# A change to a kernel

A Trainium2 kernel in raw Bass. Each change is traced through the code before it is run; then its result is given, and at the end why.

## The inputs

From the reference program:

~~~python
D_MODEL = 1024
BATCH = 1
SEQ = 512
DEPTH = 2
N_MIXERS = 2
N_ATTN_LAYERS = (DEPTH + 1) // 2
N_RWKV_LAYERS = DEPTH // 2
HEAD_DIM = 64
N_HEADS = D_MODEL // HEAD_DIM
N_META = 16
BLOCK = 128
D_FF = ((-(-8 * D_MODEL // 3)) + 255) // 256 * 256
DECAY_LORA = max(32, int(round(1.8 * D_MODEL ** 0.5 / 32)) * 32)
AAA_LORA = max(32, int(round(1.8 * D_MODEL ** 0.5 / 32)) * 32)
MV_LORA = max(32, int(round(1.3 * D_MODEL ** 0.5 / 32)) * 32)
GATE_LORA = max(32, int(round(0.6 * D_MODEL ** 0.8 / 32)) * 32)
RMS_EPS = 1e-6
GN_EPS = 64e-5
L2_EPS = 1e-12
kernel_name = 'hybrid_stickbreak_rwkv7_block'
_drawn_inputs = setup_inputs
def setup_inputs(seed: int = 0) -> dict:
    key = jax.random.key(seed)
    ks = jax.random.split(key, 32)
    D, H, N, F = D_MODEL, N_HEADS, HEAD_DIM, D_FF
    NA, NR = N_ATTN_LAYERS, N_RWKV_LAYERS
    def nrm(k, shape, scale):
        return jax.random.normal(k, shape, jnp.float32) * scale
    return {
        'x': nrm(ks[0], (BATCH, SEQ, D), 1.0),
        'meta_tokens': nrm(ks[1], (N_META, D), 1.0),
        'attn_norm': 1.0 + nrm(ks[2], (NA, D), 0.05),
        'w_qkv': nrm(ks[3], (NA, D, 3 * D), D ** -0.5),
        'w_o_attn': nrm(ks[4], (NA, D, D), D ** -0.5),
        'rwkv_norm': 1.0 + nrm(ks[5], (NR, D), 0.05),
        'rwkv_mu': jax.random.uniform(ks[6], (NR, 6, D), jnp.float32),
        'w_rkv': nrm(ks[7], (NR, 3, D, D), D ** -0.5),
        'w_o_rwkv': nrm(ks[8], (NR, D, D), D ** -0.5),
        'w0': jax.random.uniform(ks[9], (NR, D), jnp.float32, minval=-6.5, maxval=-1.5),
        'w1': nrm(ks[10], (NR, D, DECAY_LORA), D ** -0.5),
        'w2': nrm(ks[11], (NR, DECAY_LORA, D), DECAY_LORA ** -0.5),
        'a0': nrm(ks[12], (NR, D), 0.1),
        'a1': nrm(ks[13], (NR, D, AAA_LORA), D ** -0.5),
        'a2': nrm(ks[14], (NR, AAA_LORA, D), AAA_LORA ** -0.5),
        'v0': 1.0 + nrm(ks[15], (NR, D), 0.1),
        'v1': nrm(ks[16], (NR, D, MV_LORA), D ** -0.5),
        'v2': nrm(ks[17], (NR, MV_LORA, D), MV_LORA ** -0.5),
        'g1': nrm(ks[18], (NR, D, GATE_LORA), D ** -0.5),
        'g2': nrm(ks[19], (NR, GATE_LORA, D), GATE_LORA ** -0.5),
        'k_k': 0.85 + nrm(ks[20], (NR, D), 0.05),
        'k_a': 1.0 + nrm(ks[21], (NR, D), 0.05),
        'r_k': nrm(ks[22], (NR, H, N), 0.1),
        'ln_x_w': 1.0 + nrm(ks[23], (NR, D), 0.05),
        'ln_x_b': nrm(ks[24], (NR, D), 0.01),
        'ffn_norm': 1.0 + nrm(ks[25], (DEPTH, D), 0.05),
        'w_ffn_in': nrm(ks[26], (DEPTH, D, 2 * F), D ** -0.5),
        'w_ffn_out': nrm(ks[27], (DEPTH, F, D), F ** -0.5),
        'final_norm': 1.0 + nrm(ks[28], (D,), 0.05),
    }
def setup_inputs(seed=0):
    import zlib
    import numpy as np
    out = dict(_drawn_inputs(seed))
    spreads = {}
    factors = {'w1': 2.951,
     'w2': 2.902,
     'a0': 3.776,
     'v0': 72.452,
     'k_k': 2.712,
     'ln_x_w': 2.853,
     'ln_x_b': 8.0,
     'v1': 2.739,
     'v2': 2.753}
    for name, (base, spread) in spreads.items():
        noise = np.random.default_rng([zlib.crc32(name.encode()), seed]).standard_normal(out[name].shape)
        drawn = base * np.exp(spread * noise) if base else spread * noise
        out[name] = jnp.asarray(drawn.astype(out[name].dtype))
    for name, factor in factors.items():
        out[name] = (out[name] * factor).astype(out[name].dtype)
    return out
~~~

## The kernel

This version passes the check below. Parts that the changes do not touch are left out, as marked.

~~~python
import math
import concourse.bass as bass
from concourse import mybir
from concourse.alu_op_type import AluOpType as ALU
from contextlib import ExitStack
F32 = mybir.dt.float32
F32R = mybir.dt.float32r
ACT = mybir.ActivationFunctionType
ds = bass.ds
P = 128
D = 1024
T = 528
META = 16
SEQ = T - META
KT = D // P
HALF = T // 2
# ... lines 17 to 19 left out
H = 16
# ... lines 21 to 25 left out
C = 64
CHUNKS = -(-T // C)
TP = CHUNKS * C
# ... lines 29 to 48 left out
def setup(nc, d, ctx):
# ... lines 50 to 52 left out
    k.sb = lambda name, shape, dt=F32: ctx.enter_context(nc.sbuf_tensor(name, shape, dt))
# ... lines 54 to 57 left out
    k.heads, k.incl, k.strict, k.eye = (
        k.sb(n, [P, P if n == "heads" else C]) for n in ("heads", "incl", "strict", "eye"))
# ... lines 60 to 68 left out
    k.psg = ctx.enter_context(nc.psum_tensor("psg", [P, 4, 512], F32))
    k.psx = ctx.enter_context(nc.psum_tensor("psx", [P, 4, 512], F32))
# ... lines 71 to 84 left out
def vcol(k, name, which=0):
# ... lines 86 to 88 left out
    rows, _, cols = src.shape
# ... lines 90 to 112 left out
    k.t0, k.half = t0, (T - t0) // 2
# ... lines 114 to 123 left out
PAIRS = H // 2
# ... lines 125 to 129 left out
class Attention:
# ... lines 131 to 152 left out
        b.rows = area.tile("rows", [P, 2, P])
# ... lines 154 to 195 left out
    def scalar(self, act):
        k, d, b, nc = self.k, self.d, self.b, self.k.nc
        gain = vcol(k, 'attn_norm')
        for n, (name, which) in enumerate(VECTORS):
# ... lines 200 to 251 left out
        for p in range(PAIRS):
            last = p == PAIRS - 1
# ... lines 254 to 279 left out
    def vector(self, dve):
# ... lines 281 to 289 left out
        def evict(i, c):
            cols = slice(c * HALF, c * HALF + HALF)
            ps = self.banks(i)[c]
            if c == 0:
                dve.wait_ge(self.half_d.h, i + 1)
            else:
                dve.wait_ge(k.unit_done[i % 2].h, i // 2 + 1)
            freed = self.half_r if c == 0 else k.psum_free[i % 2]
            p, which = i // 3, i % 3
            if which == 0:
                nc.vector.scalar_tensor_tensor(b.q[:, cols], ps, HD ** -0.5, k.rstd[:, cols], ALU.mult,
                                               ALU.mult).then_inc(freed.h, 1)
            elif which == 1:
                nc.vector.tensor_tensor(b.kk[:, cols], ps, k.rstd[:, cols], ALU.mult).then_inc(freed.h, 1)
            else:
                if p and c == 0:
                    dve.wait_ge(self.v_saved.h, 16 * p)
                nc.vector.tensor_tensor(b.v[:, cols], ps, k.rstd[:, cols], ALU.mult).then_inc(freed.h, 1)
# ... lines 308 to 358 left out
        for p in range(PAIRS):
            last = p == PAIRS - 1
# ... lines 361 to 444 left out
    def tensor(self, pe, out):
        k, b, nc = self.k, self.b, self.k.nc
        mm = nc.tensor.matmul
# ... lines 448 to 464 left out
        def half(i, c, tiles=range(KT)):
# ... lines 466 to 472 left out
        def z(p):
# ... lines 474 to 486 left out
            for hp, ps in enumerate((k.psg, k.psx)):
                for bank, col, width, key, t0 in PIECES[:3]:
                    skip = t0 - key * P
                    size = min(width, P - skip)
# ... lines 491 to 517 left out
        def turn_v(p):
            self.wait_freed(pe, 3 * p + 2)
            pe.wait_ge(self.att_r.h, 4 * p + 2)
            for g in range(5):
                size = P if g < 4 else META
# ... lines 523 to 614 left out
    for half in range(2):
        w_in, w_out = d['w_ffn_in'][n], d['w_ffn_out'][n]
        out.append(Gemm(columns(w_in, (0, KT), lambda i, j, half=half: j * FT + half * FHALF + i), KT, FHALF,
                        fresh=fresh and half == 0))
# ... lines 619 to 635 left out
    for c, (at, size) in enumerate(spans):
# ... lines 637 to 644 left out
class Mlp:
    def __init__(self, k, n, wo, stages, nxt, first):
        self.k, self.n, self.nxt, self.tail, self.first = k, n, nxt, n == 1, first
        self.u0 = 2 * k.bodies
        self.spans = [(0, HALF), (HALF, HALF)] if n == 0 else [(META, SEQ)]
        self.t0 = self.spans[0][0]
        self.size = self.spans[0][1]
        self.gain = vcol(k, 'ffn_norm', n)
        self.srcs = [(wo.src(m // 2, m % 2), KT) for m in range(KT)]
        for half in range(2):
# ... lines 655 to 684 left out
    def wait_done(self, eng, i):
        u = self.u0 + i
        eng.wait_ge(self.k.unit_done[u % 2].h, u // 2 + 1)
# ... lines 688 to 690 left out
    def freed(self, i):
        return self.k.psum_free[(self.u0 + i) % 2].h
# ... lines 693 to 723 left out
        for half in range(2):
# ... lines 725 to 741 left out
    def vector(self, dve, b):
# ... lines 743 to 760 left out
        def low(m):
            dve.wait_ge(self.xh_r.h, m + 1)
            nc.vector.scalar_tensor_tensor(b.x_lo[:, m, self.t0:T], k.res[:, m, self.t0:T], self.gain(m),
                                           b.x_hi[:, m, self.t0:T].bitcast(F32), ALU.mult,
                                           ALU.subtract).then_inc(self.xl_r.h, 1)
        def residual(i, m):
            self.wait_done(dve, i)
            if self.n == 0 and i == 0:
                row = k.res[:, m, :]
                nc.vector.tensor_tensor(row[:, 0:HALF], row[:, 0:HALF], self.bank(i, 0), ALU.add)
                nc.vector.tensor_tensor(row[:, HALF:T], row[:, HALF:T], self.bank(i, 1), ALU.add).then_inc(self.freed(i), 1)
                return
            if self.n == 0 and i == 1:
                row = self.cols(k.res[:, m, :])
                nc.vector.tensor_tensor(row, row, k.psx[:, 0:2, 0:HALF], ALU.add).then_inc(self.freed(i), 1)
                return
            row = self.cols(k.res[:, m, :])
            nc.vector.tensor_tensor(row, row, self.psum(i % 2), ALU.add).then_inc(self.freed(i), 1)
        def residual_half(i, m, c):
            self.wait_done(dve, i)
            row = k.res[:, m, c * HALF:c * HALF + HALF]
            nc.vector.tensor_tensor(row, row, self.bank(i, c), ALU.add).then_inc(self.freed(i), 1)
# ... lines 783 to 813 left out
        for half in range(2):
            for r in range(FHALF):
# ... lines 816 to 819 left out
                nc.vector.tensor_tensor(self.cols(b.gate), self.psum(0), self.cols(k.rstd), ALU.mult)\
                    .then_inc(self.freed(g), 1)
# ... lines 822 to 828 left out
                nc.vector.tensor_tensor(self.cols(b.up), self.psum(1), self.cols(k.rstd), ALU.mult)\
                    .then_inc(self.freed(g + 1), 1)
# ... lines 831 to 836 left out
                if r == FHALF - 1:
                    dve.wait_ge(self.mh_r.h, c + 1)
                    nc.vector.tensor_tensor(b.mid_lo[:, r, self.t0:T], b.up[:, self.t0:T],
                                            b.mid_hi[:, r, self.t0:T].bitcast(F32), ALU.subtract).then_inc(self.ml_r.h, 1)
# ... lines 841 to 858 left out
    def tail_scalar(self, act, b):
        k, nc = self.k, self.k.nc
        nc.scalar.preload_act_table_set("natural_log_exp_and_others")
        for m in range(KT):
# ... lines 863 to 868 left out
            if m == 4:
                act.wait_ge(self.turned.h, 1)
                for g in range(GROUPS):
                    nc.scalar.activation(b.tok[:, g, 0:D // 2], k.psx[:, g, :], ACT.Copy).then_inc(self.copied.h, 1)
# ... lines 873 to 883 left out
        k, nc, first = self.k, self.k.nc, self.nxt
# ... lines 885 to 958 left out
    def gpsimd(self, pool, b):
# ... lines 960 to 965 left out
        for half in range(2):
            for r in range(FHALF - 1):
                c = half * FHALF + r
                pool.wait_ge(self.mh_r.h, c + 1)
                nc.gpsimd.tensor_tensor(b.mid_lo[:, r, self.t0:T], b.up[:, self.t0:T],
                                        b.mid_hi[:, r, self.t0:T].bitcast(F32), ALU.subtract).then_inc(self.ml_r.h, 1)
    def tensor(self, pe, b):
# ... lines 973 to 978 left out
        def products(i, rows, x_hi, x_lo, count, spans=None):
# ... lines 980 to 986 left out
        for half in range(2):
# ... lines 988 to 1008 left out
            for m in range(2 * KT if halved else KT):
                i = self.out_unit(half, m)
                u = begin(i)
                spans = [m // KT] if halved else range(len(self.spans))
# ... lines 1013 to 1034 left out
        k, (at, size) = self.k, self.spans[c]
# ... lines 1036 to 1042 left out
        k, first = self.k, self.first
# ... lines 1044 to 1083 left out
    mids, rows = Area(k.nc, r.base + 4 * arr, r.put_base), Area(k.nc, r.base + 2 * arr, r.base + 3 * arr)
# ... lines 1085 to 1090 left out
    def at(name, shape, offset, dt=F32):
# ... lines 1092 to 1121 left out
    for n, (first, second, rank) in LORA.items():
# ... lines 1123 to 1128 left out
    for n, which in (('r', 0), ('k', 1), ('v_big', 2)):
# ... lines 1130 to 1136 left out
class Area:
    def __init__(self, nc, at, end):
        self.nc, self.at, self.end = nc, at, end
    def tile(self, name, shape, dt=F32):
        size = 4
        for n in shape[1:]:
            size *= n
        at = -(-self.at // 32) * 32
        assert at + size <= self.end, name
        self.at = at + size
# ... lines 1147 to 1151 left out
R_UNITS = (23, 25, 26, 27, 28, 29, 30, 31)
FRONT_UNITS = 32
MIX_V, MIX_W, MIX_K, MIX_G, MIX_A, MIX_R = (KT * n for n in range(6))
class Front:
    def __init__(self, k, d, r, mus, lora, u0):
        self.k, self.d, self.r, self.u0 = k, d, r, u0
# ... lines 1158 to 1161 left out
        for first, second, name in ((V1, V2, 'v'), (W1, W2, 'w'), (A1, A2, 'a')):
# ... lines 1163 to 1179 left out
    def dest(self, n):
# ... lines 1181 to 1184 left out
        return r.b_hi[:, m, :], low[:, m, PAD:TP]
    def wait_done(self, eng, i):
        u = self.u0 + i
        eng.wait_ge(self.k.unit_done[u % 2].h, u // 2 + 1)
    def wait_freed(self, eng, i):
        u = self.u0 + i
# ... lines 1191 to 1196 stand in the diff
        eng.wait_ge((self.odd_r if m % 2 else self.even_r).h, c * KT // 2 + m // 2 + 1)
    def cols(self, c, skip=0):
        return slice(c * HALF + skip, c * HALF + HALF + skip)
    def normalize_half(self, dve, m, c):
# ... lines 1201 to 1203 left out
        k.nc.vector.scalar_tensor_tensor(r.xn[:, m, self.cols(c, 1)], k.res[:, m, self.cols(c)], vcol(k, 'rwkv_norm')(m),
                                         k.rstd[:, self.cols(c)], ALU.mult, ALU.mult).then_inc(self.xn_r.h, 1)
    def part_half(self, act, m, c):
# ... lines 1207 to 1209 left out
        self.k.nc.scalar.activation(self.r.tmp[m][:, self.cols(c)], self.r.xn[:, m, self.cols(c, 1)], ACT.Copy,
                                    scale=self.r.omu[:, self.omu[0], m:m + 1]).then_inc(self.part_r.h, 1)
    def mix_half(self, dve, m, c):
        if m == 0 and c == 0:
            dve.wait_ge(self.pads_r.h, 1)
# ... lines 1215 to 1222 left out
    def low_half(self, dve, m, c):
        hi, lo = self.dest(m)
        dve.wait_ge(self.hi_r.h, KT * c + m + 1)
        self.k.nc.vector.tensor_tensor(lo[:, self.cols(c)], self.r.tmp[m][:, self.cols(c)], hi[:, self.cols(c)].bitcast(F32),
                                       ALU.subtract).then_inc((self.odd_r if m % 2 else self.even_r).h, 1)
# ... lines 1228 to 1241 left out
    def high(self, act, n):
        if n == MIX_W:
            act.wait_ge(self.spilled.h, 16)
        if n in (MIX_K, MIX_G, MIX_A, MIX_R):
            self.wait_done(act, {MIX_K: V_UNITS[-1], MIX_G: W1, MIX_A: G1 + 1, MIX_R: K_UNITS[-1]}[n])
        act.wait_ge(self.mix_r.h, KT + n + 1)
        self.k.nc.scalar.activation(self.dest(n)[0], self.r.tmp[n % AHEAD][:], ACT.Copy).then_inc(self.hi_r.h, 1)
# ... lines 1249 to 1253 left out
    def sync(self, sp):
# ... lines 1255 to 1257 left out
        for i in range(2, FRONT_UNITS):
            unit_load(k, sp, self.u0 + i, self.srcs[i], KT)
            if i == 3:
                sp.dma_start(r.kk_in[:, :, PAD:TP], k.v_first).then_inc(self.vf_in.h, 16)
    def scalar(self, act):
        k, r, nc = self.k, self.r, self.k.nc
        def second(which, out, bias):
            for m in range(KT):
# ... lines 1266 to 1269 left out
                nc.scalar.activation(real(out, m), k.psx[:, 2 * (m % 2):2 * (m % 2) + 2, 0:HALF], ACT.Sigmoid,
                                     bias=bias(m)).then_inc(self.turn_r.h, 1)
        def evict(out, units, m):
            self.wait_done(act, units[m])
            nc.scalar.activation(real(out, m), halves(k, (self.u0 + units[m]) % 2), ACT.Copy)\
                .then_inc(self.freed(units[m]), 1)
        def hidden(i, rank, index):
# ... lines 1277 to 1282 stand in the diff
                                 halves(k, (self.u0 + G1 + j) % 2)[0:G_HALF], ACT.Sigmoid).then_inc(self.freed(G1 + j), 1)
        def k_evict(m):
            act.wait_ge(self.v_step.h, 2 * m + 1)
            evict(r.kk_in, K_UNITS, m)
        def square(m):
# ... lines 1288 to 1290 left out
            nc.scalar.activation(r.sq[m % 2][:].rearrange("p (a b) -> p a b", a=2), real(r.kk_in, m), ACT.Square,
                                 scale=vcol(k, 'k_k')(m)).then_inc(self.sq_r.h, 1)
        def key_scale(m):
# ... lines 1294 to 1296 left out
            nc.scalar.activation(r.ka[m % 2], r.aa[:, m, PAD:TP], ACT.Identity, scale=vcol(k, 'k_a')(m),
                                 bias=r.omka[:, m:m + 1]).then_inc(self.ka_r.h, 1)
        def parts(first, last):
            for n in range(first, last + 1):
# ... lines 1301 to 1333 left out
        nc.scalar.activation(r.hid[:].rearrange("p (a b) -> p a b", a=2), halves(k, (self.u0 + W1) % 2)[0:C],
                             ACT.Tanh).then_inc(self.freed(W1), 1)
        self.weights_hi(act, 12)
        self.wait_freed(act, W1)
        nc.scalar.activation(r.hid_hi[:], r.hid[:], ACT.Copy).then_inc(self.hid_h.h, 1)
# ... lines 1339 to 1378 left out
        highs(44, 47)
        square(7)
# ... lines 1381 to 1387 stand in the diff
        nc.scalar.activation(r.n16[:], r.n16[:], ACT.Sqrt).then_inc(self.root_r.h, 1)
        key_scale(0)
        key_scale(1)
        self.weights_hi(act, 27)
# ... lines 1392 to 1408 stand in the diff
        nc.scalar.preload_act_table_set("natural_log_exp_and_others")
# ... lines 1410 to 1418 stand in the diff
            for n in ns:
                self.mix(dve, n)
# ... lines 1421 to 1424 left out
        def v_evict(m):
            i = V_UNITS[m]
            j, out = (self.u0 + i) % 2, real(r.vv, m)
            self.wait_done(dve, i)
            dve.wait_ge(self.turn_r.h, m + 1)
            nc.vector.tensor_tensor(out, real(r.kk_in, m), halves(k, j), ALU.subtract).then_inc(self.v_step.h, 1)
            dve.wait_ge(self.v_step.h, 2 * m + 1)
            nc.vector.tensor_tensor(out, out, real(r.rr, m), ALU.mult).then_inc(self.v_step.h, 1)
            dve.wait_ge(self.v_step.h, 2 * m + 2)
            nc.vector.tensor_tensor(out, out, halves(k, j), ALU.add).then_inc(self.freed(i), 1)
        def hidden_low(i, rank, index):
            dve.wait_ge(self.hid_h.h, index + 1)
            nc.vector.tensor_tensor(r.hid_lo[0:rank, :].rearrange("p (a b) -> p a b", a=2),
                                    halves(k, (self.u0 + i) % 2)[0:rank],
                                    r.hid_hi[0:rank, :].bitcast(F32).rearrange("p (a b) -> p a b", a=2),
                                    ALU.subtract).then_inc(self.freed(i), 1)
# ... lines 1441 to 1497 left out
        nc.vector.tensor_tensor(r.hid_lo[:], r.hid[:], r.hid_hi[:].bitcast(F32), ALU.subtract).then_inc(self.hid_l.h, 1)
# ... lines 1499 to 1503 left out
        mixed(28, 29)
        self.weights_lo(dve, 16)
# ... lines 1506 to 1512 stand in the diff
        mixed(32, 33, 34, 35)
        self.weights_lo(dve, 19)
# ... lines 1515 to 1528 left out
        nc.vector.tensor_scalar(r.n16[:].rearrange("p (a b) -> p a b", a=2), k.psx[0:H, 0:2, 0:HALF], 1e-24, None,
# ... lines 1530 to 1541 left out
        nc.vector.tensor_tensor(r.ghid_lo, r.ghid[:], r.ghid_hi[:].bitcast(F32), ALU.subtract)
# ... lines 1543 to 1550 left out
        self.weights_lo(dve, 31)
        key_unit(6)
        key_unit(7)
# ... lines 1554 to 1560 stand in the diff
        k, r, nc = self.k, self.r, self.k.nc
        n = VECTORS.index(('k_a', 0))
        at = VECTORS.index(('mu', 0))
# ... lines 1564 to 1585 left out
        nc.gpsimd.memset(r.xn[:, :, 0:1], 0.0).then_inc(self.pads_r.h, 1)
        pool.wait_ge(self.rs_r.h, 2)
# ... lines 1588 to 1594 stand in the diff
        for m in range(KT):
            pool.wait_ge(self.kk_r.h, 2 * m + 1)
            pool.wait_ge(self.ka_r.h, m + 1)
            done = nc.gpsimd.tensor_tensor(r.aa[:, m, PAD:TP], r.aa[:, m, PAD:TP], r.xn[:, m, PAD:TP], ALU.mult)
# ... lines 1599 to 1602 left out
        pool.wait_ge(self.kk_r.h, 2 * KT)
        nc.gpsimd.tensor_tensor(r.ch.bk[:, :, 0, :], r.aa[:, :, 0:C], r.ch.w_inv[:], ALU.mult)
# ... lines 1605 to 1611 stand in the diff
            pe.wait_ge(k.psum_free[u % 2].h, u // 2 + 1)
            return u % 2
# ... lines 1614 to 1635 stand in the diff
            j = u % 2
            pe.wait_ge(k.lo_ready[j].h, u // 2 + 1)
            pe.sem_inc(k.psum_free[j].h, 1)
            for m in range(KT):
# ... lines 1640 to 1642 left out
                for half in range(2):
                    cols = slice(half * HALF, half * HALF + HALF)
                    for a, (w, x) in enumerate(((k.w_hi, r.hid_hi), (k.w_hi, r.hid_lo), (k.w_lo, r.hid_hi))):
                        done = nc.tensor.matmul(k.psx[:, 2 * (m % 2) + half, 0:HALF], w[j][0:rank, m, :], x[0:rank, cols],
# ... lines 1647 to 1732 left out
        rows = slice(C * hp, C * hp + C)
# ... lines 1734 to 1750 left out
HC = C // 2
# ... lines 1752 to 1755 left out
def chunk_stage(k, r, g2, wo):
    nc = k.nc
    with ExitStack() as tmp:
# ... lines 1759 to 1761 left out
        ch = r.ch
        ch.state = sb("state", [P, KT, C])
        ar, bkt = [ch.ar0, sb("ar1", [P, KT, 2, C])], [sb(f"bkt{q}", [P, KT, 2, C]) for q in range(2)]
        uv, arm = ([sb(f"{n}{q}", [P, H, C]) for q in range(2)] for n in ("uv", "arm"))
        xt, av = ([sb(f"{n}{q}", [P, KT, C]) for q in range(2)] for n in ("xt", "av"))
        w_end = [sb(f"w_end{q}", [P, KT, 1]) for q in range(2)]
        bk, akm = ch.bk, sb("akm", [P, H, C])
        low, xs, wt = (sb(n, [P, KT, C]) for n in ("low", "xs", "wt"))
# ... lines 1770 to 1783 left out
        a_ps, l_ps, wy_ps, s_ps = bank[1], bank[3], bank[3], bank[6]
        dt_ps, dx_ps, t_ps = (k.psg[:, n, 0:KT * HC].rearrange("p (m c) -> p m c", c=HC) for n in range(3))
        first_s_ps, first_t_ps = (k.psx[:, n, 0:KT * HC].rearrange("p (m c) -> p m c", c=HC) for n in (2, 3))
        pair_ps, u_ps = k.psx[:, 0:2, :], k.psx[:, 2:4, :]
# ... lines 1788 to 1806 left out
        def chunk(t, c):
            return t[:, :, ds(c * C, C)]
# ... lines 1809 to 1814 left out
        u0 = 2 * k.bodies
        with nc.Block() as block:
# ... lines 1817 to 1827 left out
            def _(act):
                def decays(n):
                    nc.scalar.activation(ch.w_ext[:, :, 1:C + 1], chunk(r.gs, n), ACT.Exp, scale=DECAY)
                    nc.scalar.activation(ch.w_inv[:], chunk(r.gs, n), ACT.Exp, scale=-DECAY).then_inc(exps.h, 1)
                def copy_v(n):
                    nc.scalar.activation(vc[:, :, 1, :], chunk(r.vv, n), ACT.Copy).then_inc(vc_r.h, 1)
                def eyes(p):
                    nc.scalar.activation(block_cols_of_pairs(xt[p][:], 1, 0).rearrange("p m g w -> p m (g w)"),
                                         over_pairs(ch.eye[:].rearrange("p (g two) -> p g two", two=2)[:, :, 0]), ACT.Copy)
                    nc.scalar.activation(block_cols_of_pairs(xs[:], 1, 1).rearrange("p m g w -> p m (g w)"),
                                         over_pairs(ch.eye[:].rearrange("p (g two) -> p g two", two=2)[:, :, 1]),
                                         ACT.Copy).then_inc(eye_r.h, 1)
                def step(c, q, chain, prep, ahead):
                    n, p = c + 1, 1 - q
                    if prep:
                        act.wait_ge(lps.h, n + 1)
                        nc.scalar.activation(low[:], l_ps, ACT.Copy).then_inc(low_r.h, 1)
                        act.wait_ge(tb_d.h, n + 1)
                        nc.scalar.activation(bkt[p][:].rearrange("p m a c -> p (m a) c"),
                                             pair_ps.rearrange("p b (m c) -> p (b m) c", c=C),
                                             ACT.Copy).then_inc(bkt_r.h, 1)
                        act.wait_ge(tv_d.h, n + 1)
                        nc.scalar.activation(uv[p][C:P, :, :].rearrange("p (two m) c -> p m two c", two=2),
                                             pair_ps[C:P].rearrange("p b (m two c) -> p (b m) two c", two=2, c=C), ACT.Copy)\
                            .then_inc(uvv_r.h, 1)
                    if chain:
                        act.wait_ge(u_d.h, c + 1)
                        nc.scalar.activation(uv[q][0:C, :, :], u_ps[0:C].rearrange("p b (m c) -> p (b m) c", c=C),
                                             ACT.Copy).then_inc(u_r.h, 1)
                    if prep:
                        if c > 0:
                            act.wait_ge(state_r.h, c)
                        nc.scalar.activation(w_end[p][:], r.gs[:, :, ds(n * C + C - 1, 1)], ACT.Exp,
# ... lines 1861 to 1864 left out
                        if c == -1:
                            act.wait_ge(g_in.h, 2 * 16)
                            nc.scalar.activation(r.g_hi[:], r.g_raw[:], ACT.Copy).then_inc(g_hi.h, 1)
                    if chain and not prep:
                        act.wait_ge(dx_d.h, level_count(c, levels - 1))
# ... lines 1870 to 1877 stand in the diff
                            nc.scalar.activation(chunk(r.gs, c), gate_ps.rearrange("p (m c) -> p m c", c=C), ACT.Copy)\
                                .then_inc(gate_r.h, 1)
                        if levels_of(n) == levels:
                            act.wait_ge(t_d.h, level_count(n, levels - 1))
                            nc.scalar.activation(quarter[:], t_ps, ACT.Copy).then_inc(quarter_r.h, 1)
                        act.wait_ge(av_d.h, n + 1)
                        nc.scalar.activation(av[p][:], a_ps, ACT.Copy).then_inc(av_r.h, 1)
# ... lines 1885 to 1891 left out
            def _(pool):
                def products(n):
# ... lines 1894 to 1896 left out
                    nc.gpsimd.tensor_tensor(bk[:, :, 0, :], chunk(r.aa, n), ch.w_inv[:], ALU.mult)
                    nc.gpsimd.tensor_tensor(bk[:, :, 1, :], chunk(r.kk_in, n), ch.w_inv[:], ALU.mult).then_inc(bk_r.h, 1)
                def step(c, q, chain, prep, ahead):
# ... lines 1900 to 1909 left out
            def _(dve):
                def products(n, p):
                    dve.wait_ge(exps.h, n + 1)
                    if n == 0:
                        nc.vector.memset(ch.state[:], 0.0).then_inc(ones_r.h, 1)
# ... lines 1915 to 1922 stand in the diff
                    dve.wait_ge(lps.h, n + 1)
                    odd = block_cols_of_pairs(xt[p][:], 1, 1).rearrange("p m g w -> p m (g w)")
# ... lines 1925 to 1940 left out
                def next_xt(n, p, e):
                    dve.wait_ge(dx_d.h, level_count(n, e))
                    if e == levels - 1:
                        for rows in (slice(0, HC), slice(C, C + HC)):
                            part = xt[p][rows, :, HC:C]
                            last = nc.vector.tensor_tensor(part, part, dt_ps[rows, :, :], ALU.subtract)
                        last.then_inc(xt_r.h, 1)
                    else:
                        w = 2 ** (e + 1)
                        part = block_cols_of_pairs(xt[p][:], w, 1)
                        nc.vector.tensor_tensor(part, part, dt_ps.rearrange("p m (g w) -> p m g w", w=w),
                                                ALU.subtract).then_inc(xt_r.h, 1)
                def next_xs(n, e):
                    w = 2 ** (e + 1)
                    if e == levels - 2:
                        nc.vector.tensor_tensor(xs[:, :, 0:w], xs[:, :, 0:w], dx_ps[:, :, 0:w], ALU.subtract)\
                            .then_inc(xs_r.h, 1)
                    elif e < levels_of(n) - 1:
                        part = block_cols_of_pairs(xs[:], w, 0)
                        nc.vector.tensor_tensor(part, part, dx_ps.rearrange("p m (g w) -> p m g w", w=w),
                                                ALU.subtract).then_inc(xs_r.h, 1)
                quad_ps = pair_ps.rearrange("p b (m c) -> p b m c", c=2 * C)
                def masks(mask):
                    rows, _ = mask.shape
                    return mask.rearrange("p (o a c) -> p o a c", o=1, a=1).broadcast_to([rows, 2, KT // 2, C])
                def pairs(half):
# ... lines 1967 to 1975 stand in the diff
                    n, p = c + 1, 1 - q
                    if c == 0:
                        dve.wait_ge(g_hi.h, 1)
                        nc.vector.tensor_tensor(r.g_lo[:], r.g_raw[:], r.g_hi[:].bitcast(F32), ALU.subtract).then_inc(g_lo.h, 1)
                    if prep:
                        first_xt(n, p)
                        first_xs(n)
# ... lines 1983 to 1991 stand in the diff
                    if prep:
                        next_xt(n, p, 0)
# ... lines 1994 to 2011 left out
                    if chain and prep:
# ... lines 2013 to 2026 left out
            def _(pe):
                mm = nc.tensor.matmul
                def settle():
# ... lines 2030 to 2039 stand in the diff
                    for m in range(KT):
                        for h, _, rows in heads[2 * m:2 * m + 2]:
                            mm(first_t_ps[rows, m, :], bk[rows, m, 0, :], block_cols(ar[p][rows, m, 0, :], 1, 1)
                               .rearrange("p g w -> p (g w)"), start=True, stop=True)
                        for h, _, rows in heads[2 * m:2 * m + 2]:
                            mm(first_s_ps[across(rows), m, :], ar[p][rows, m, 0, :], block_cols(bk[rows, m, 0, :], 1, 0)
                               .rearrange("p g w -> p (g w)"), start=True, stop=True)
                        for h, _, rows in heads[2 * m:2 * m + 2]:
                            last = mm(l_ps[rows, m, :], ar[p][rows, m, 0, :], bk[rows, m, 0, :], start=True, stop=True)
                    last.then_inc(lps.h, 1)
                def turn_bk(n):
                    if n:
                        pe.wait_ge(arm_r.h, 2 * n)
                    for m in range(KT):
                        last = nc.tensor.transpose(pair_ps[:, m // 4, (m % 4) * P:(m % 4) * P + P],
                                                   bk[:, m, :, :].rearrange("p a c -> p (a c)"), k.ident[:])
                    last.then_inc(tb_d.h, 1)
                def turn_v(n):
# ... lines 2058 to 2060 left out
                    for m in range(KT):
                        last = nc.tensor.transpose(pair_ps[:, m // 4, (m % 4) * P:(m % 4) * P + P],
                                                   vc[:, m, :, :].rearrange("p a c -> p (a c)"), k.ident[:])
# ... lines 2064 to 2079 stand in the diff
                    pe.wait_ge(arm_r.h, 2 * n + 2)
                    pe.wait_ge(xs_r.h, xs_count(n, levels_of(n) - 1))
                    settle()
                    for h, m, rows in heads:
                        last = mm(a_ps[rows, m, :], akm[C:P, at(h), :], uv[p][C:P, at(h), :], start=True, stop=True)
                    last.then_inc(av_d.h, 1)
                def times_x(n, p, e, beside=None):
# ... lines 2087 to 2092 left out
                    for m in range(KT):
# ... lines 2094 to 2096 left out
                        for h, _, rows in heads[2 * m:2 * m + 2]:
                            to = across(rows)
                            if e == levels - 1:
                                last = mm(t_ps[to.start:to.start + HC, m, :], low[rows, m, 0:HC], xt[p][rows, m, HC:C],
                                          start=True, stop=True)
                            else:
                                last = mm(t_ps[to, m, :].rearrange("p (g w) -> p g w", w=w), low[rows, m, :],
                                          block_cols(xt[p][rows, m, :], w, 1), start=True, stop=True)
                    last.then_inc(t_d.h, 1)
                def x_times(n, e):
# ... lines 2107 to 2113 left out
                    for m in range(KT):
                        for h, _, rows in heads[2 * m:2 * m + 2]:
                            at_x = across(rows)
                            if e == levels - 1:
                                low_rows, at_x = slice(rows.start, rows.start + HC), slice(at_x.start, at_x.start + HC)
                                last = mm(dt_ps[low_rows, m, :], xs[at_x, m, 0:HC], quarter[at_x, m, :], start=True, stop=True)
                            else:
                                last = mm(dt_ps[rows, m, :].rearrange("p (g w) -> p g w", w=w), xs[at_x, m, :],
                                          block_cols(turned[e][at_x, m, :], w, 1), start=True, stop=True)
                        if e < levels_of(n) - 1:
                            for h, _, rows in heads[2 * m:2 * m + 2]:
                                at_x = across(rows)
                                if e == levels - 2:
                                    last = mm(dx_ps[at_x, m, 0:w], turned[e][at_x, m, :], xs[at_x, m, 0:w],
                                              start=True, stop=True)
                                else:
                                    last = mm(dx_ps[at_x, m, :].rearrange("p (g w) -> p g w", w=w), turned[e][at_x, m, :],
                                              block_cols(xs[at_x, m, :], w, 0), start=True, stop=True)
                    last.then_inc(dx_d.h, 1)
                def begin_w(c, prep):
# ... lines 2134 to 2140 stand in the diff
                    if m == KT - 1 and rows.start:
                        done.then_inc(w_d.h, 1)
                def chain_u(c, q):
                    pe.wait_ge(wt_r.h, c + 1)
                    settle()
                    for h, m, rows in heads:
                        last = mm(u_ps[0:C, h % 2, m * C:m * C + C], xt[q][rows, m, :], wt[rows, m, :], start=True,
                                  stop=True)
                    last.then_inc(u_d.h, 1)
                def y_state_product(c, q, m, rows):
                    mm(wy_ps[rows, m, :], ch.state[rows, m, :], ar[q][rows, m, 1, :], start=m == 0, stop=True,
                       skip_group_check=True)
                def chain_y(c, q):
                    pe.wait_ge(u_r.h, c + 1)
                    for h, m, rows in heads:
                        last = mm(wy_ps[rows, m, :], uv[q][:, at(h), :], arm[q][:, at(h), :], start=False, stop=True,
# ... lines 2157 to 2162 stand in the diff
                    last.then_inc(s_d.h, 1)
                def gate(m, j):
                    if m == 0 and j == 0:
                        pe.wait_ge(g_lo.h, 1)
                    for a, (w, x) in enumerate(((r.g_hi, r.ghid_hi), (r.g_hi, r.ghid_lo), (r.g_lo, r.ghid_hi))):
                        done = mm(gate_ps, w[:, j, m, :], x[:, j, META:T], start=j == 0 and a == 0, stop=j == 1 and a == 2,
                                  skip_group_check=True)
                    if j == 1:
# ... lines 2171 to 2182 stand in the diff
                        turn_v(n)
                        x_times(n, 0)
# ... lines 2185 to 2187 left out
                    if chain:
# ... lines 2189 to 2191 left out
                    if prep:
                        times_x(n, p, 1, y_state)
                        quads(n, p, 0, (0,))
                        x_times(n, 1)
                        quads(n, p, 0, (1,))
                        times_x(n, p, 2)
# ... lines 2198 to 2204 stand in the diff
                        if levels_of(n) == levels:
                            quads(n, p, 1, (0,))
# ... lines 2207 to 2211 left out
                    if chain and prep:
# ... lines 2213 to 2222 left out
def rwkv_arrays(k):
# ... lines 2224 to 2227 left out
    r.ch = State()
    r.ch.mk = k.sem("chunk_masks")
    r.ch.incl, r.ch.strict, r.ch.eye, r.ch.first_t, r.ch.first_s, r.ch.cross = (
        k.incl, k.strict, k.eye, k.first_t, k.first_s, k.cross)
    area = Area(k.nc, k.high_base, SBUF_END)
    r.base = area.at = -(-area.at // 32) * 32
    r.gs, r.aa, r.rr, r.xn, r.vv, r.kk_in = (area.tile(n, [P, KT, TP]) for n in ("gs", "aa", "rr", "xn", "vv", "kk_in"))
    r.free = area.at
    first = Area(k.nc, r.free, SBUF_END)
    r.ch.exps = k.sem("c_exps")
    r.ch.w_ext, r.ch.w_inv = first.tile("w_ext", [P, KT, C + 1]), first.tile("w_inv", [P, KT, C])
    r.ch.bk, r.ch.ar0 = first.tile("bk", [P, KT, 2, C]), first.tile("ar0", [P, KT, 2, C])
# ... lines 2240 to 2260 left out
    rows = k.res[:].rearrange("p a b -> p (a b)")
# ... lines 2262 to 2266 left out
class Output:
# ... lines 2268 to 2282 left out
    def scalar(self, act):
        k, nc = self.k, self.k.nc
        def high(m):
            act.wait_ge(self.fin_r.h, m + 1)
            nc.scalar.activation(k.x_hi[:, m, META:T], self.fin[m % 2], ACT.Copy).then_inc(self.xh_r.h, 1)
        for m in range(KT):
# ... lines 2289 to 2292 left out
            if m >= 2:
                act.wait_ge(self.y_r.h, 2 * (m - 2) + 1)
# ... lines 2295 to 2300 left out
    def vector(self, dve):
# ... lines 2302 to 2308 left out
        def finish(m):
            q = m % 2
            dve.wait_ge(self.rs_r.h, 2 * m + 2)
            nc.vector.scalar_tensor_tensor(self.u[q], self.center[q], lnw(m), self.rs[q], ALU.mult, ALU.mult)\
                .then_inc(self.y_r.h, 1)
            dve.wait_ge(self.y_r.h, 2 * m + 1)
            nc.vector.scalar_tensor_tensor(self.u[q], self.u[q], lnb(m), self.bon[q], ALU.add, ALU.add)\
                .then_inc(self.y_r.h, 1)
            dve.wait_ge(self.y_r.h, 2 * m + 2)
# ... lines 2318 to 2326 left out
        for m in range(KT):
            q = m % 2
            dve.wait_ge(self.sums_d.h, m + 1)
            nc.vector.tensor_tensor(self.bon[q], self.bonus[q], r.vv[:, m, self.late], ALU.mult).then_inc(self.bon_r.h, 1)
# ... lines 2331 to 2345 left out
    def tensor(self, pe, out):
        k, r, nc = self.k, self.r, self.k.nc
        mm = nc.tensor.matmul
        def head_sums(m):
            q = m % 2
            if m >= 2:
                pe.wait_ge(self.y_r.h, 2 * (m - 2) + 1)
# ... lines 2353 to 2355 left out
            mm(self.bonus[q], r.heads[:], self.prod[q], start=True, stop=True).then_inc(self.sums_d.h, 1)
        def variance(m):
# ... lines 2358 to 2361 left out
            mm(self.var[q], r.heads[:], self.sq[q], start=True, stop=True).then_inc(self.var_d.h, 1)
# ... lines 2363 to 2392 left out
~~~

## The check

Each version is built for the chip and then run in the instruction-level simulator with its race detector on. The run must end, and the outputs must be finite and agree with the reference within bounds. A version can fail by a data race, a semaphore race, a deadlock, NaN or inf, wrong values, a read of memory that it has not written, or a refusal by the build. The simulator fills memory that was never written with NaN and refuses most reads of bytes that still belong to an earlier tile. The race detector takes semaphore waits and drains, with what follows from them, as order. Queue order serves between TensorE's matmuls and transposes, except in the row-tile case below; on another engine it does not order a compute instruction's write after an earlier compute instruction's read, whatever the distance. It also counts as data races, when nothing orders them, two engines on one PSUM bank and 32-partition quadrant, reads included; two matmuls from different row tiles of one tiling mode into one bank and quadrant; and two Pool instructions in which different Q7 cores both read or both write the same 16 partitions, the cores being counted from each operand's start partition. A wait on an engine's compute instruction covers its earlier compute instructions. Most reads of SBUF or PSUM bytes last written under another tensor's name are refused, padding included.

## Change 1, to the kernel above

~~~diff
--- before.py
+++ after.py
@@ -1191,6 +1191,8 @@
         eng.wait_ge(self.k.psum_free[u % 2].h, u // 2 + 2)
     def freed(self, i):
         return self.k.psum_free[(self.u0 + i) % 2].h
+    def spans(self, n):
+        return [(META, SEQ)] if n >= MIX_R else [(0, HALF), (HALF, HALF)]
     def wait_low(self, eng, n):
         eng.wait_ge((self.odd_r if n % 2 else self.even_r).h, KT // 2 + n // 2 + 1)
     def wait_low_half(self, eng, m, c):
@@ -1277,6 +1279,11 @@
             self.wait_done(act, i)
             nc.scalar.activation(r.hid_hi[0:rank, :].rearrange("p (a b) -> p a b", a=2), halves(k, (self.u0 + i) % 2)[0:rank],
                                  ACT.Copy).then_inc(self.hid_h.h, 1)
+        def r_evict(m):
+            i = R_UNITS[m]
+            self.wait_done(act, i)
+            nc.scalar.activation(r.rr[:, m, C:TP], k.psg[:, 2 * ((self.u0 + i) % 2), :], ACT.Copy)\
+                .then_inc(self.freed(i), 1)
         def gate_hidden(j):
             self.wait_done(act, G1 + j)
             nc.scalar.activation(r.ghid[:, j, :].rearrange("p (a b) -> p a b", a=2),
@@ -1381,7 +1388,7 @@
         hidden(A1, LORA['a'][2], 2)
         self.weights_hi(act, 24)
         self.weights_hi(act, 25)
-        evict(r.rr, R_UNITS, 0)
+        r_evict(0)
         second(2, r.aa, vcol(k, 'a0'))
         self.weights_hi(act, 26)
         act.wait_ge(self.clip_r.h, 1)
@@ -1392,17 +1399,17 @@
         self.wait_done(act, A2)
         self.wait_freed(act, G1 + 1)
         nc.scalar.activation(r.ghid_hi[:], r.ghid[:], ACT.Copy).then_inc(self.gh_hi.h, 1)
-        evict(r.rr, R_UNITS, 1)
+        r_evict(1)
         self.weights_hi(act, 28)
-        evict(r.rr, R_UNITS, 2)
+        r_evict(2)
         key_scale(2)
         key_scale(3)
         self.weights_hi(act, 29)
-        evict(r.rr, R_UNITS, 3)
+        r_evict(3)
         key_scale(4)
         key_scale(5)
         self.weights_hi(act, 30)
-        evict(r.rr, R_UNITS, 4)
+        r_evict(4)
         key_scale(6)
         key_scale(7)
         self.weights_hi(act, 31)
@@ -1410,9 +1417,9 @@
         act.wait_ge(self.norm_r.h, 2)
         nc.scalar.activation(r.ch.w_ext[:, :, 1:C + 1], r.gs[:, :, 0:C], ACT.Exp, scale=DECAY)
         nc.scalar.activation(r.ch.w_inv[:], r.gs[:, :, 0:C], ACT.Exp, scale=-DECAY).then_inc(r.ch.exps.h, 1)
-        evict(r.rr, R_UNITS, 5)
-        evict(r.rr, R_UNITS, 6)
-        evict(r.rr, R_UNITS, 7)
+        r_evict(5)
+        r_evict(6)
+        r_evict(7)
     def vector(self, dve):
         k, r, nc = self.k, self.r, self.k.nc
         def mixed(*ns):
@@ -1506,7 +1513,7 @@
         mixed(30, 31)
         lowered(28, 30)
         self.weights_lo(dve, 17)
-        dve.wait_ge(self.pads_r.h, 6)
+        dve.wait_ge(self.pads_r.h, 5)
         running(0)
         running(1)
         self.weights_lo(dve, 18)
@@ -1554,7 +1561,7 @@
         nc.vector.memset(r.ch.w_ext[:, :, 0:1], 1.0).then_inc(self.v_step.h, 1)
         dve.wait_ge(self.v_step.h, 2 * KT + 1)
         dve.wait_ge(r.ch.exps.h, 1)
-        dve.wait_ge(self.pads_r.h, 7)
+        dve.wait_ge(self.pads_r.h, 6)
         dve.wait_ge(self.kk_r.h, 2 * KT)
         nc.vector.tensor_tensor(r.ch.ar0[:, :, 0, :], r.xn[:, :, 0:C], r.ch.w_ext[:, :, 0:C], ALU.mult)
     def gpsimd(self, pool):
@@ -1588,7 +1595,7 @@
         nc.gpsimd.memset(r.reset[:], 1.0).then_inc(k.pads.h, 1)
         pool.wait_ge(k.pads.h, 9)
         nc.gpsimd.memset(r.reset[:].rearrange("p (c t) -> p c t", t=C)[:, :, 0:1], 0.0)
-        for t in (r.gs, r.aa, r.rr, r.vv, r.kk_in):
+        for t in (r.gs, r.aa, r.vv, r.kk_in):
             nc.gpsimd.memset(t[:, :, 0:PAD], 0.0).then_inc(self.pads_r.h, 1)
         pool.wait_ge(self.mix_r.h, 7 * KT)
         nc.gpsimd.memset(r.xn[:, :, 0:PAD], 0.0).then_inc(self.pads_r.h, 1)
@@ -1605,7 +1612,6 @@
         nc.gpsimd.tensor_tensor(r.ch.bk[:, :, 1, :], r.kk_in[:, :, 0:C], r.ch.w_inv[:], ALU.mult)
     def tensor(self, pe, second_sums):
         k, r, nc = self.k, self.r, self.k.nc
-        spans = [(0, HALF), (HALF, HALF)]
         def begin(i):
             u = self.u0 + i
             pe.wait_ge(k.lo_ready[u % 2].h, u // 2 + 1)
@@ -1614,22 +1620,22 @@
         def row_products(i, n, c):
             j, t = (self.u0 + i) % 2, n % KT
             hi, lo = self.dest(n)
-            at, size = spans[c]
+            at, size = self.spans(n)[c]
             for a, (w, x) in enumerate(((k.w_hi[j], hi), (k.w_hi[j], lo), (k.w_lo[j], hi))):
                 done = nc.tensor.matmul(k.psg[:, 2 * j + c, 0:size], w[:, t, :], x[:, at:at + size],
                                         start=t == 0 and a == 0, stop=t == KT - 1 and a == 2)
-            if t == KT - 1 and c == 1:
+            if t == KT - 1 and c == len(self.spans(n)) - 1:
                 done.then_inc(k.unit_done[j].h, 1)
         def unit(i, first):
             begin(i)
-            for c in range(2):
+            for c in range(len(self.spans(first))):
                 for t in range(KT):
                     row_products(i, first + t, c)
         def unit_by_rows(i, first):
             begin(i)
             for t in range(KT):
                 self.wait_low(pe, first + t)
-                for c in range(2):
+                for c in range(len(self.spans(first))):
                     row_products(i, first + t, c)
         def second(i, rank, which):
             u = self.u0 + i
@@ -1870,8 +1876,9 @@
                         for j in range(2):
                             unit_hi(k, act, u0 + j, KT)
                     if chain:
-                        act.wait_ge(y_d.h, c + 1)
-                        nc.scalar.activation(chunk(r.xn, c), wy_ps, ACT.Copy).then_inc(y_r.h, 1)
+                        if c:
+                            act.wait_ge(y_d.h, c)
+                            nc.scalar.activation(chunk(r.xn, c), wy_ps, ACT.Copy).then_inc(y_r.h, 1)
                     if prep:
                         if chain:
                             act.wait_ge(gate_d.h, c + 1)
@@ -1915,8 +1922,8 @@
                         dve.wait_ge(ones_r.h, 1)
                     else:
                         nc.vector.tensor_tensor(ar[p][:, :, 0, :], chunk(r.xn, n), ch.w_ext[:, :, 0:C], ALU.mult)
-                    nc.vector.tensor_tensor(ar[p][:, :, 1, :], chunk(r.rr, n), ch.w_ext[:, :, 1:C + 1],
-                                            ALU.mult).then_inc(ar_r.h, 1)
+                        nc.vector.tensor_tensor(ar[p][:, :, 1, :], chunk(r.rr, n), ch.w_ext[:, :, 1:C + 1],
+                                                ALU.mult).then_inc(ar_r.h, 1)
                 def eye_cols(odd):
                     return over_pairs(ch.eye[:].rearrange("p (g two) -> p g two", two=2)[:, :, odd])
                 def first_xt(n, p):
@@ -1967,9 +1974,13 @@
                     return slice(half * KT // 2, (half + 1) * KT // 2)
                 def keys(n, half):
                     dve.wait_ge(quad.h, 2 * n + half + 1)
-                    nc.vector.tensor_tensor(akm[C:P, :, :].rearrange("p (b m) c -> p b m c", b=2)[:, :, pairs(half), :],
-                                            quad_ps[C:P, :, :, 0:C], masks(ch.strict[C:P, :]), ALU.mult)
+                    done = nc.vector.tensor_tensor(akm[C:P, :, :].rearrange("p (b m) c -> p b m c", b=2)[:, :, pairs(half), :],
+                                                   quad_ps[C:P, :, :, 0:C], masks(ch.strict[C:P, :]), ALU.mult)
+                    if n == 0:
+                        done.then_inc(arm_r.h, 1)
                 def reads(n, p, half):
+                    if n == 0:
+                        return
                     nc.vector.tensor_tensor(arm[p][:].rearrange("p (b m) c -> p b m c", b=2)[:, :, pairs(half), :],
                                             quad_ps[:, :, :, C:2 * C], masks(ch.incl[:]), ALU.mult).then_inc(arm_r.h, 1)
                 def step(c, q, chain, prep, ahead):
@@ -1983,9 +1994,12 @@
                         next_t(n, 0)
                     if chain:
                         dve.wait_ge(av_r.h, c + 1)
-                        dve.wait_ge(w_d.h, c + 1)
-                        nc.vector.scalar_tensor_tensor(wt[:], wy_ps, -1.0, av[q][:], ALU.mult, ALU.subtract)\
-                            .then_inc(wt_r.h, 1)
+                        if c:
+                            dve.wait_ge(w_d.h, c)
+                            nc.vector.scalar_tensor_tensor(wt[:], wy_ps, -1.0, av[q][:], ALU.mult, ALU.subtract)\
+                                .then_inc(wt_r.h, 1)
+                        else:
+                            nc.vector.tensor_scalar(wt[:], av[q][:], -1.0, None, ALU.mult).then_inc(wt_r.h, 1)
                         if not prep:
                             for j in range(2):
                                 unit_lo(k, dve, u0 + j, KT)
@@ -2030,10 +2044,11 @@
                     pe.sem_inc(settled.h, 1)
                 def l_products(n, p):
                     if n:
-                        pe.wait_ge(ar_r.h, n + 1)
+                        pe.wait_ge(ar_r.h, n)
                         pe.wait_ge(bk_r.h, n)
                     if n > 1:
-                        pe.wait_ge(y_r.h, n - 1)
+                        if n > 2:
+                            pe.wait_ge(y_r.h, n - 2)
                         pe.wait_ge(s_step.h, n - 1)
                         pe.wait_ge(gate_r.h, n - 1)
                     settle()
@@ -2064,16 +2079,15 @@
                     last.then_inc(tv_d.h, 1)
                 def quads(n, p, half, parts=(0, 1)):
                     if half == 0 and parts[0] == 0:
-                        if n == 0:
-                            pe.wait_ge(ar_r.h, 1)
                         pe.wait_ge(uvv_r.h, n + 1)
                     elif half == 1 and parts[0] == 0:
                         pe.wait_ge(arm_r.h, 2 * n + 1)
                     first = half * KT + parts[0] * KT // 2
+                    size = P if n else C
                     for h, m, rows in heads[first:first + len(parts) * KT // 2]:
-                        last = mm(pair_ps[:, h % 2, (m % 4) * P:(m % 4) * P + P],
+                        last = mm(pair_ps[:, h % 2, (m % 4) * P:(m % 4) * P + size],
                                   bk[rows, m, :, :].rearrange("p a c -> p (a c)"),
-                                  ar[p][rows, m, :, :].rearrange("p a c -> p (a c)"), start=True, stop=True)
+                                  ar[p][rows, m, :, :].rearrange("p a c -> p (a c)")[:, 0:size], start=True, stop=True)
                     if parts[-1] == 1:
                         last.then_inc(quad.h, 1)
                 def a_v(n, p):
@@ -2134,7 +2148,7 @@
                     if c:
                         pe.wait_ge(state_r.h, c)
                         if not prep:
-                            pe.wait_ge(y_r.h, c)
+                            pe.wait_ge(y_r.h, c - 1)
                         settle()
                 def w_product(c, q, m, rows):
                     done = mm(wy_ps[rows, m, :], ar[q][rows, m, 0, :], ch.state[rows, m, :], start=True, stop=True)
@@ -2157,6 +2171,8 @@
                                   skip_group_check=True)
                     last.then_inc(y_d.h, 1)
                 def chain_s(c, q):
+                    if c == 0:
+                        pe.wait_ge(u_r.h, 1)
                     for h, m, rows in heads:
                         last = mm(s_ps[rows, m, :], bkt[q][:].rearrange("p m a c -> p m (a c)")[:, m, rows],
                                   uv[q][:, at(h), :], start=True, stop=True)
@@ -2171,12 +2187,12 @@
                         done.then_inc(gate_d.h, 1)
                 def step(c, q, chain, prep, ahead):
                     n, p = c + 1, 1 - q
-                    w = (lambda m, rows: w_product(c, q, m, rows)) if chain else None
-                    y_state = (lambda m, rows: y_state_product(c, q, m, rows)) if chain else None
+                    w = (lambda m, rows: w_product(c, q, m, rows)) if c > 0 else None
+                    y_state = (lambda m, rows: y_state_product(c, q, m, rows)) if c > 0 else None
                     if prep:
                         l_products(n, p)
                         turn_bk(n)
-                    if chain:
+                    if c > 0:
                         begin_w(c, prep)
                     if prep:
                         times_x(n, p, 0, w)
@@ -2198,7 +2214,7 @@
                     else:
                         for h, m, rows in heads:
                             y_state(m, rows)
-                    if chain:
+                    if c > 0:
                         chain_y(c, q)
                     if prep:
                         x_times(n, 2)
~~~

### Trace

1. Hunks in order.
 - Front gains `spans(n)`: one span (16, 512) for n >= 40, else two of 264.
 - `r_evict(m)` copies one psg bank to `r.rr[:, m, C:TP]`; it replaces eight `evict(r.rr, ...)` calls.
 - DVE waits on `pads_r` go 6 to 5 and 7 to 6; the pad memset of `r.rr` goes.
 - `row_products`, `unit` and `unit_by_rows` take their spans from the method.
 - Chunk stage, ACT: the y copy of chunk 0 goes, `y_d` wait is c.
 - DVE: `ar[..., 1, :]` is skipped for n = 0 with its `ar_r`; `keys(0)` increments `arm_r`, `reads(0)` returns; `wt` for c = 0 is -av.
 - PE: waits on `ar_r` and `y_r` shift, `quads(0)` is 64 columns wide, `chain_s(0)` waits `u_r`, and w, y_state, `begin_w` and `chain_y` run only for c > 0.

2. Shapes. CHUNKS = 9, TP = 576, so padding is 576 - 528 = 48. Token t is at column 48 + t, so token 16 is at 64 = C. `x[:, 16:528]` gives 512 columns. They go to `k.psg[:, 2 * j + 0, 0:512]`, 2048 bytes, exactly one bank. `r_evict` reads `k.psg[:, 2 * ((self.u0 + i) % 2), :]`, the same j and bank, into columns 64:576, also 512. Values land at the right tokens. The fp32 PSUM read is legal for ScalarE.

3. Unit completion. For R, c only takes 0 and `c == len(self.spans(n)) - 1` is 0 == 0 at t = 7, so one `unit_done` per unit. For other n the last c is 1, as before. `start` is at t = 0, a = 0 of the single span. In `unit_by_rows` the order is t outer, c inner; with one span the flags still open once and close once. `r_evict` keeps one `freed` increment. Counts match.

4. Can `self.spans` collide with an attribute of Front? Part of `__init__` is left out; the old `tensor` used a local `spans`, and no printed line assigns `self.spans` in Front.

5. Pads. Pool increments: `r.xn[:, :, 0:1]` gives 1, the four arrays 5, `r.xn[:, :, 0:PAD]` 6. The DVE waits 5 before `running` and 6 before the ar0 product are the exact totals. Is `r.rr[:, :, 0:48]` read anywhere? Printed readers are `real(r.rr, m)` in `v_evict`, after the Sigmoid writes, and `chunk(r.rr, n)`, now n >= 1 only, columns 64 up. Output reads `self.late`, whose definition is left out; it multiplies against META:T sized results (`k.x_hi[:, m, META:T]`), 512 columns, consistent with 64:576.

6. ar0 plane 1 is unwritten for chunk 0. Readers at n = 0: `l_products` uses plane 0; `quads` slices `[:, 0:size]` with size 64, plane 0; `y_state_product` runs for c > 0. At chunk 2 `products` writes both planes of ar0. No unwritten read. The Front's last DVE product supplies plane 0 before this Block, as before.

7. `ar_r`: products(1) makes 1, products(n) makes n, and `l_products(n)` waits n. The removed `ar_r` 1 wait in `quads(0)` protected only plane 1. Does another line wait on `ar_r`, such as before `decays(n + 1)` overwrites `w_ext`? Lines 1861 to 1864 are left out, so that stays unknown; the removed product was also the read of `w_ext` that chunk 0 needed protected in this Block.

8. `arm_r`: keys(0, 0) gives 1, keys(0, 1) gives 2; then each `reads` adds one, 2n + 2 after chunk n. `quads(n, half 1)` waits 2n + 1, and `a_v(0)` waits 2 after both `akm` halves are written. `turn_bk(1)` waits 2, so the chunk 0 reads of pair_ps are over. `keys(0)` reads columns 0:64 of each 128, just what the narrow `quads` wrote.

9. wt. Old: wy * -1 - av with a zero state, giving -av. New: `tensor_scalar(wt, av[q], -1.0, ...)`, same value, after `av_r` 1. `w_d` now counts chunks 1 up: c = 1 waits 1, c = 8 waits 8. The write of `wt` at c = 1 follows chain_u(0): w_product(1) is later in TensorE order and its completion is waited for. Closed.

10. y counts. `chain_y(c)` gives `y_d` = c, ACT waits c, `y_r` = c. `l_products(n)` needs chunk n - 2 evicted: `y_r` >= n - 2; n = 2 has no y in bank 3. At n = 2 bank 3 was last read by ACT's `low` copy for n = 1. The copy's result feeds `times_x(1, ...)`, whose product reads `low`; its wait is in left-out lines, needed for that read anyway. `begin_w(8)` waits 7, chunk 7's copy. Good.

11. State at c = 0. The first PE read is at c = 1 behind `state_r` 1. The memset remains with its `ones_r` wait. The update lines are left out but chain_s(0) still supplies `s_d`.

12. chain_s(0) reads `uv[q]` rows 0:C from ACT's u copy and writes bank 6, which `u_ps` also covers. Skipping chain_y removed `pe.wait_ge(u_r.h, c + 1)`; the new `if c == 0: pe.wait_ge(u_r.h, 1)` restores it. Rows C:P were ordered by `uvv_r` in `quads`. Does PE touch banks 6 or 7 between chain_u(0) and this wait? Printed: `x_times(n, 2)` writes banks 0 and 1, `quads(n, p, 1, (0,))` banks 4 and 5. The `gate` calls and the bank of `gate_ps` are left out; if gate came first in bank 7 it could meet ACT's u read. No printed line shows that.

13. Row tiles. `begin_w(0)` also dropped a `settle()`. It stood before writes of bank 3 that are gone too. times_x(1, 0) writes bank 2 from `rows` to `across(rows)`, the same pairing as earlier writes there. a_v, chain_u and l_products keep their own `settle()`.

14. Other rewrites at c = 1. uv[0] rows C:P are rewritten after `tv_d` 3, a transpose issued after chain_s(0). `arm[0]` was never used for chunk 0. `chunk(r.gs, 0)` is still rewritten after `gate_d` 1, and the PE waits for chunk 1 operands from ACT come after the earlier ACT reads of `gs`. The `xn` chunk 0 copy is dropped and holds only padding and meta tokens, outside the output range.

15. Weighing. Every printed counter shift agrees with its producer, and the dropped work concerns only padding and meta tokens' receptance and outputs, and at c = 0 the w product with a zero state. The riskiest new access is chain_s(0) on `uv` and bank 6, closed by `pe.wait_ge(u_r.h, 1)`. What remains open is confined to left-out lines, among them another `ar_r` wait and the position of `gate`. The forecast is a pass.

Verdict before the run: it passes the check (chance of passing: 77 in 100).

### Result

The version passed the check. It also gave the right result on a Trainium2 chip.

## Why change 1 passed

A near version failed with a data race:

~~~text
RaceCondition: Single-core race (core 0)
READ(uv0_10759) without proper synchronization with prior op WRITE(uv0_10759) which is Activation instruction #607, but this READ is only synchronized with Activation instructions through #606.
Prior Instruction I-10817 : ACT Activation wait:S[c_u_done]>=1 out=[dt.float32@uv0_10759_set:[[1024, 64], [1, 1024]]] in=[dt.float32@psx_set+1024:[[2048, 64], [1, 1024]], 0, 1, 0] func=ActivationFunctionType.Copy  update:S[c_u]++1
[cut]
~~~

From that version to this one:

~~~diff
--- before.py
+++ after.py
@@ -2172,4 +2172,6 @@
                     last.then_inc(y_d.h, 1)
                 def chain_s(c, q):
+                    if c == 0:
+                        pe.wait_ge(u_r.h, 1)
                     for h, m, rows in heads:
                         last = mm(s_ps[rows, m, :], bkt[q][:].rearrange("p m a c -> p m (a c)")[:, m, rows],
~~~

The place most easily broken is `chain_s(0)`. It reads `uv[q]`, whose rows `0:C` ACT writes from `u_ps`. For c = 0 the change skips `chain_y`, and with it `pe.wait_ge(u_r.h, c + 1)`, which in the earlier kernel stood ahead of `chain_s` on the TensorE queue and so covered its read too. The added `if c == 0: pe.wait_ge(u_r.h, 1)` puts that order back; for c > 0 `chain_y` still supplies it.

The near version lacks only those two lines. Its message names the pair: a READ of `uv0_10759`, synchronized with Activation through #606, against the write by Activation instruction #607. That instruction is the `u` copy: it waits `S[c_u_done]>=1`, reads `psx_set+1024`, which is `u_ps = k.psx[:, 2:4, :]`, writes 64 rows of 1024, and increments `c_u`. The part of the message shown does not print the reading instruction; the differing lines make it `chain_s(0)`.

The deciding rule is that engines run independently and order each other only through semaphores, stated by the Trainium skill's architecture overview and enforced by the race detector. The other dropped chunk 0 work has its counts shifted to match: `ar_r` n, `y_d` c, `w_d` c, and `arm_r` 2 from `keys(0)`.

The trace in hindsight. The forecast was right. Step 12 decided it: it tied the skipped `chain_y` wait to the read of `uv[q]` and to the line that restores it. One statement in step 13 is false: `begin_w(0)` dropped no `settle()`, since the call stands under `if c:` and never ran for c = 0. This does not change the verdict. Steps 4, 5, 7, 10, 11 and 12 rested partly on left-out lines: an attribute named `spans`, `self.late`, other `ar_r` waits, the wait before `low` is read, the state update, and where `gate` runs. The passing run settles these for the simulator, and the correct result on the chip agrees with it, though one chip run does not prove each order.

To carry over. When a change skips a block for one iteration, list the waits inside it and check every later instruction on that engine's queue that relied on them, here the read of `uv[q]` in `chain_s`.
